# A change to a kernel

A Trainium2 kernel in Tile for eight cores. Each change is traced through the code before it is run; then its result is given, and at the end why.

## The reference

~~~python
import math
import jax, jax.numpy as jnp
from jax import lax
import numpy as np
D_MODEL = 1024
BATCH = 1
SEQ = 512
DEPTH = 1
DEC_BATCH = 1
DEC_SEQ = 512
PAST_LEN = 128
N_HEADS = 8
QK_NOPE_DIM = 128
QK_ROPE_DIM = 64
QK_HEAD_DIM = QK_NOPE_DIM + QK_ROPE_DIM
V_HEAD_DIM = 128
Q_LORA_RANK = 384
KV_LORA_RANK = 256
ATTN_WIDTH = N_HEADS * V_HEAD_DIM
CONV_WIDTH = D_MODEL
CONV_KERNEL = 31
CONV_PAD = (CONV_KERNEL - 1) // 2
ROPE_THETA = 10000.0
Q_BLOCK = 128
EPS = 1e-6
SPLIT_SIZES = (Q_LORA_RANK, KV_LORA_RANK, QK_ROPE_DIM, ATTN_WIDTH, 2 * CONV_WIDTH, CONV_WIDTH, D_MODEL, D_MODEL)
D_IN = Q_LORA_RANK + KV_LORA_RANK + QK_ROPE_DIM + ATTN_WIDTH + 2 * CONV_WIDTH + CONV_WIDTH + D_MODEL + D_MODEL
kernel_name = "hybrid_mla_conformer_gated_encoder"
def rms_norm(x, g):
    xf = x.astype(jnp.float32)
    y = xf * lax.rsqrt(jnp.mean(xf * xf, axis=-1, keepdims=True) + EPS) * g.astype(jnp.float32)
    return y.astype(x.dtype)
def layer_norm(x, g, b):
    xf = x.astype(jnp.float32)
    mu = jnp.mean(xf, axis=-1, keepdims=True)
    var = jnp.mean(jnp.square(xf - mu), axis=-1, keepdims=True)
    y = (xf - mu) * lax.rsqrt(var + EPS) * g.astype(jnp.float32) + b.astype(jnp.float32)
    return y.astype(x.dtype)
def split_columns(p):
    outs = []
    off = 0
    for n in SPLIT_SIZES:
        outs.append(p[..., off:off + n])
        off += n
    return outs
def rope_tables(seq_len, dtype):
    half = QK_ROPE_DIM // 2
    inv_freq = 1.0 / (ROPE_THETA ** (jnp.arange(half, dtype=jnp.float32) / half))
    ang = jnp.arange(seq_len, dtype=jnp.float32)[:, None] * inv_freq[None, :]
    return jnp.cos(ang).astype(dtype)[None, :, None, :], jnp.sin(ang).astype(dtype)[None, :, None, :]
def apply_rope(x, cos, sin):
    x1, x2 = x[..., :QK_ROPE_DIM // 2], x[..., QK_ROPE_DIM // 2:]
    return jnp.concatenate([x1 * cos - x2 * sin, x2 * cos + x1 * sin], axis=-1)
def blocked_attention(q, k, v):
    B, S, H, dh = q.shape
    nb = S // Q_BLOCK
    scale = 1.0 / math.sqrt(QK_HEAD_DIM)
    qb = jnp.transpose(q.reshape(B, nb, Q_BLOCK, H, dh), (1, 0, 2, 3, 4))
    def one_block(qi):
        s = jnp.einsum('bqhd,bkhd->bhqk', qi, k).astype(jnp.float32) * scale
        p = jax.nn.softmax(s, axis=-1).astype(v.dtype)
        return jnp.einsum('bhqk,bkhd->bqhd', p, v)
    o = lax.map(one_block, qb)
    return jnp.transpose(o, (1, 0, 2, 3, 4)).reshape(B, S, H * V_HEAD_DIM)
def hybrid_layer(x, norm_g, w_in, q_lora_g, w_uq, kv_lora_g, w_ukv, q_head_g, k_head_g, w_o_attn,
                 dw_kernel, dw_bias, conv_ln_g, conv_ln_b, w_pw2, w_out):
    B, S, _ = x.shape
    h = rms_norm(x, norm_g)
    proj = jnp.einsum('bsd,de->bse', h, w_in)
    c_q, c_kv, k_rope, gate_a, conv_in, gate_c, mg_a, mg_c = split_columns(proj)
    q = jnp.einsum('bsr,re->bse', rms_norm(c_q, q_lora_g), w_uq).reshape(B, S, N_HEADS, QK_HEAD_DIM)
    kv = jnp.einsum('bsr,re->bse', rms_norm(c_kv, kv_lora_g), w_ukv).reshape(B, S, N_HEADS, QK_NOPE_DIM + V_HEAD_DIM)
    k_nope, v = kv[..., :QK_NOPE_DIM], kv[..., QK_NOPE_DIM:]
    k_rope_h = jnp.broadcast_to(k_rope[:, :, None, :], (B, S, N_HEADS, QK_ROPE_DIM))
    k = jnp.concatenate([k_nope, k_rope_h], axis=-1)
    q = rms_norm(q, q_head_g)
    k = rms_norm(k, k_head_g)
    cos, sin = rope_tables(S, x.dtype)
    q = jnp.concatenate([q[..., :QK_NOPE_DIM], apply_rope(q[..., QK_NOPE_DIM:], cos, sin)], axis=-1)
    k = jnp.concatenate([k[..., :QK_NOPE_DIM], apply_rope(k[..., QK_NOPE_DIM:], cos, sin)], axis=-1)
    attn = blocked_attention(q, k, v)
    y_a = jnp.einsum('bse,ed->bsd', attn * jax.nn.silu(gate_a), w_o_attn)
    u = conv_in[..., :CONV_WIDTH] * jax.nn.sigmoid(conv_in[..., CONV_WIDTH:])
    kern = dw_kernel.astype(u.dtype)[:, None, :]
    u = lax.conv_general_dilated(u, kern, window_strides=(1,), padding=[(CONV_PAD, CONV_PAD)],
                                 dimension_numbers=('NWC', 'WIO', 'NWC'),
                                 feature_group_count=CONV_WIDTH) + dw_bias
    u = jax.nn.silu(layer_norm(u, conv_ln_g, conv_ln_b)) * jax.nn.silu(gate_c)
    y_c = jnp.einsum('bsc,cd->bsd', u, w_pw2)
    merged = jax.nn.sigmoid(mg_a) * y_a + jax.nn.sigmoid(mg_c) * y_c
    return x + jnp.einsum('bsd,de->bse', merged, w_out)
def setup_float32(seed: int = 0) -> dict:
    key = jax.random.key(0)
    ks = jax.random.split(key, 20)
    f32 = jnp.float32
    def w(k, shape, fan_in):
        return jax.random.normal(k, shape, f32) * (fan_in ** -0.5)
    def gain(k, shape):
        return 1.0 + 0.02 * jax.random.normal(k, shape, f32)
    return {
        "x_prompt": jax.random.normal(ks[0], (BATCH, SEQ, D_MODEL), f32),
        "x_sample": jax.random.normal(ks[1], (DEC_BATCH, DEC_SEQ, D_MODEL), f32),
        "norm_g": gain(ks[2], (DEPTH, D_MODEL)),
        "w_in": w(ks[3], (DEPTH, D_MODEL, D_IN), D_MODEL),
        "q_lora_g": gain(ks[4], (DEPTH, Q_LORA_RANK)),
        "w_uq": w(ks[5], (DEPTH, Q_LORA_RANK, N_HEADS * QK_HEAD_DIM), Q_LORA_RANK),
        "kv_lora_g": gain(ks[6], (DEPTH, KV_LORA_RANK)),
        "w_ukv": w(ks[7], (DEPTH, KV_LORA_RANK, N_HEADS * (QK_NOPE_DIM + V_HEAD_DIM)), KV_LORA_RANK),
        "q_head_g": gain(ks[8], (DEPTH, QK_HEAD_DIM)),
        "k_head_g": gain(ks[9], (DEPTH, QK_HEAD_DIM)),
        "w_o_attn": w(ks[10], (DEPTH, ATTN_WIDTH, D_MODEL), ATTN_WIDTH),
        "dw_kernel": w(ks[11], (DEPTH, CONV_KERNEL, CONV_WIDTH), CONV_KERNEL),
        "dw_bias": 0.02 * jax.random.normal(ks[12], (DEPTH, CONV_WIDTH), f32),
        "conv_ln_g": gain(ks[13], (DEPTH, CONV_WIDTH)),
        "conv_ln_b": 0.02 * jax.random.normal(ks[14], (DEPTH, CONV_WIDTH), f32),
        "w_pw2": w(ks[15], (DEPTH, CONV_WIDTH, D_MODEL), CONV_WIDTH),
        "w_out": w(ks[16], (DEPTH, D_MODEL, D_MODEL), D_MODEL),
    }
def reference_float32(x_prompt, x_sample, norm_g, w_in, q_lora_g, w_uq, kv_lora_g, w_ukv, q_head_g, k_head_g,
              w_o_attn, dw_kernel, dw_bias, conv_ln_g, conv_ln_b, w_pw2, w_out):
    y_prompt = x_prompt
    y_sample = x_sample
    for l in range(DEPTH):
        layer_args = (norm_g[l], w_in[l], q_lora_g[l], w_uq[l], kv_lora_g[l], w_ukv[l], q_head_g[l], k_head_g[l],
                      w_o_attn[l], dw_kernel[l], dw_bias[l], conv_ln_g[l], conv_ln_b[l], w_pw2[l], w_out[l])
        y_prompt = hybrid_layer(y_prompt, *layer_args)
        y_sample = hybrid_layer(y_sample, *layer_args)
    return (y_prompt, y_sample)
_drawn_inputs = setup_float32
def setup_float32(seed=0):
    import zlib
    import numpy as np
    out = dict(_drawn_inputs(seed))
    spreads = {}
    factors = {'norm_g': 8.0,
     'q_lora_g': 8.0,
     'kv_lora_g': 8.0,
     'q_head_g': 8.0,
     'k_head_g': 8.0,
     'dw_bias': 25.884,
     'conv_ln_g': 37.222,
     'conv_ln_b': 38.838}
    for name, (base, spread) in spreads.items():
        noise = np.random.default_rng([zlib.crc32(name.encode()), seed]).standard_normal(out[name].shape)
        drawn = base * np.exp(spread * noise) if base else spread * noise
        out[name] = __import__('jax').numpy.asarray(drawn.astype(out[name].dtype))
    for name, factor in factors.items():
        out[name] = (out[name] * factor).astype(out[name].dtype)
    return out
def setup_inputs():
    return {k: jnp.asarray(v).astype(jnp.bfloat16) for k, v in setup_float32(0).items()}
def reference(**inputs):
    out = reference_float32(**{k: v.astype(jnp.float32) for k, v in inputs.items()})
    return jax.tree.map(lambda v: v.astype(jnp.bfloat16), out)
~~~

## The kernel

This version passes the check below.

~~~python
import contextlib
import math
import numpy as np
import ml_dtypes
import concourse.bass as bass
from concourse.libnrt import PhysicalAddress, get_dma_mask_from_physical, physical_to_logical_core_id
from concourse import mybir
BF = mybir.dt.bfloat16
F32 = mybir.dt.float32
F16 = mybir.dt.float16
I32 = mybir.dt.int32
AF = mybir.ActivationFunctionType
OP = mybir.AluOpType
AX = mybir.AxisListType
ABH = ("core_a", "core_b", "hbm")
GROUPS = [list(range(8))]
EPS = 1e-6
def input_shard_spec():
    return {
        "x_prompt": (None, ABH, None),
        "x_sample": (None, ABH, None),
        "w_uq": (None, None, ABH),
        "w_ukv": (None, None, ABH),
        "dw_kernel": (None, None, ABH),
        "dw_bias": (None, ABH),
    }
def _consts():
    b = ml_dtypes.bfloat16
    mask = np.zeros((128, 32), np.float32)
    for p in range(128):
        mask[p, p % 32] = 0.5
    sel = np.zeros((32, 4, 8), np.float32)
    for s in range(4):
        for i in range(8):
            sel[4 * i + s, s, i] = 1.0
    selp = np.zeros((128, 32), np.float32)
    selp[:32] = sel.reshape(32, 32)
    cb = np.concatenate([mask, selp], axis=1).astype(b)
    half = 32
    inv = 1.0 / (10000.0 ** (np.arange(half, dtype=np.float32) / np.float32(half)))
    ang = np.arange(512, dtype=np.float32)[None, :] * inv.astype(np.float32)[:, None]
    c, s = np.cos(ang).astype(np.float32), np.sin(ang).astype(np.float32)
    ct = np.concatenate([c, c, -s, s], axis=0).astype(np.float32)
    return cb, ct
def kernel(tc, ins, outs):
    nc = tc.nc
    cb_np, ct_np = _consts()
    cb_d = nc.inline_tensor(cb_np, name="cb_const")
    ct_d = nc.inline_tensor(ct_np, name="ct_const")
    w_in = ins["w_in"]
    E = mybir.EngineType
    with tc.sbuf_pool(name="sb", bufs=1) as sb, tc.psum_pool(name="ps", bufs=8) as psp, tc.sbuf_pool(name="tf", bufs=4) as tf, tc.sbuf_pool(name="ab", bufs=3) as ab:
        with contextlib.ExitStack() as order:
            order.enter_context(tc.manual_schedule(engines={E.PE, E.SP, E.DVE, E.Activation}))
            _body(tc, nc, ins, outs, w_in, cb_d, ct_d, sb, psp, tf, ab)
def _body(tc, nc, ins, outs, w_in, cb_d, ct_d, sb, psp, tf, ab):
    def T(name, shape, dt=BF, tag=None):
        return sb.tile(shape, dt, name=name, tag=tag or name)
    def F(name, shape):
        return tf.tile(shape, F32, name=name, tag="f")
    def PS(name):
        return psp.tile([128, 512], F32, name=name, tag="b")
    mm = nc.tensor.matmul
    sp, act, dve, pool = nc.sync, nc.scalar, nc.vector, nc.gpsimd
    wz = T("wz", [128, 512], tag="junk")
    dve.memset(wz[:], 0.0)
    wps = PS("wps")
    for _ in range(10):
        mm(wps[:], lhsT=wz[:, 0:128], rhs=wz[:], start=True, stop=True)
    xt = T("xt", [128, 1024])
    sp.dma_start(out=xt[0:64, :], in_=ins["x_prompt"][0])
    act.dma_start(out=xt[64:128, :], in_=ins["x_sample"][0])
    identt = T("identt", [128, 128])
    pool.memset(identt[:], 0.0)
    pool.affine_select(out=identt[:], in_=identt[:], compare_op=OP.not_equal, fill=1.0, base=0, pattern=[[-1, 128]], channel_multiplier=1)
    ident = identt[:]
    gn = T("gn", [8, 128])
    act.dma_start(out=gn[:], in_=ins["norm_g"][0].rearrange("(c p) -> c p", p=128))
    cb = T("cb", [128, 64])
    mask = cb[:, 0:32]
    sel = cb[0:32, 32:64]
    wlat = [T(f"wlat{h}", [128, 4, 768], tag=f"R{h}") for h in range(2)]
    for h in range(4):
        sp.dma_start(
            out=wlat[h // 2][:, 2 * (h % 2) : 2 * (h % 2) + 2, 0:704],
            in_=w_in[0, h * 256 : h * 256 + 256, 0:704].rearrange("(c p) e -> p c e", p=128),
        )
    dwk = T("dwk", [32, 128])
    dve.memset(dwk[:], 0.0)
    gl = T("gl", [5, 128])
    pool.dma_start(out=gl[0:3, :], in_=ins["q_lora_g"][0].rearrange("(c p) -> c p", p=128))
    pool.dma_start(out=gl[3:5, :], in_=ins["kv_lora_g"][0].rearrange("(c p) -> c p", p=128))
    pool.dma_start(out=dwk[0:31, :], in_=ins["dw_kernel"][0])
    gr = T("gr", [2, 128])
    for i, g in enumerate(("q_head_g", "k_head_g")):
        pool.dma_start(out=gr[i : i + 1, 0:64], in_=ins[g][0][128:192].unsqueeze(0))
    gh = T("gh", [19, 128])
    for i, g in enumerate(("q_head_g", "k_head_g")):
        pool.dma_start(out=gh[i : i + 1, :], in_=ins[g][0][0:128].unsqueeze(0))
    pool.dma_start(out=gh[2:3, :], in_=ins["dw_bias"][0].rearrange("(c p) -> c p", p=128))
    pid = nc.sync.partition_id()
    def load_cols(t, col, n):
        sp.dma_start(out=t[:], in_=w_in[0, :, bass.ds(col, n)].rearrange("(c p) e -> p c e", p=128))
    wca = T("wca", [128, 8, 128])
    wcb = T("wcb", [128, 8, 128])
    load_cols(wcb, pid * 128 + 2752, 128)
    sp.dma_start(out=cb[:], in_=cb_d[:, :])
    sp.dma_start(out=gh[3:11, :], in_=ins["conv_ln_g"][0].rearrange("(c p) -> c p", p=128))
    sp.dma_start(out=gh[11:19, :], in_=ins["conv_ln_b"][0].rearrange("(c p) -> c p", p=128))
    eps1 = T("eps1", [128, 1], F32)
    dve.memset(eps1[:], EPS)
    warm = T("warm", [128, 1], F32)
    act.activation(warm[:], eps1[:], AF.Sqrt)
    ones = T("ones", [128, 128])
    dve.memset(ones[:], 1.0)
    halfm = T("halfm", [128, 128])
    dve.memset(halfm[:], 0.5)
    eps192 = T("eps192", [128, 1], F32)
    dve.memset(eps192[:], 192.0 * EPS)
    junk = T("junk2", [128, 1024], tag="sqkn")
    ssx = T("ssx", [128, 1], F32)
    ssx2 = T("ssx2", [128, 1], F32)
    act.activation(junk[:, 0:512], xt[:, 0:512], AF.Square, accum_out=ssx[:])
    dve.scalar_tensor_tensor(out=junk[:, 512:1024], in0=xt[:, 512:1024], scalar=1.0, in1=xt[:, 512:1024], op0=OP.mult, op1=OP.mult, accum_out=ssx2[:])
    ssx3 = T("ssx3", [128, 1], F32)
    dve.tensor_scalar(ssx3[:], ssx2[:], 1.0 / 1024, EPS, op0=OP.mult, op1=OP.add)
    stdx = T("stdx", [128, 1], F32)
    act.activation(stdx[:], ssx[:], AF.Sqrt, scale=1.0 / 1024, bias=ssx3[:])
    rx = T("rx", [128, 1], F32)
    dve.reciprocal(rx[:], stdx[:])
    dx = T("dx", [128, 128])
    dve.tensor_scalar(dx[:], ident, rx[:], None, op0=OP.mult)
    for h in range(2):
        act.copy(wlat[h][:, :, 704:736], wlat[h][:, :, 672:704])
        act.copy(wlat[h][:, :, 736:768], wlat[h][:, :, 640:672])
    hown = [T(f"hown{b}", [128, 2, 128]) for b in range(4)]
    hall = [T(f"hall{b}", [128, 2, 8, 128]) for b in range(4)]
    Gn = T("Gn", [128, 8], F32)
    gps = PS("gps")
    tps = [PS(f"tp{b}") for b in range(4)]
    for b in range(4):
        tp = tps[b]
        for c in range(2):
            k = 2 * b + c
            mm(tp[:, c * 128 : c * 128 + 128], lhsT=xt[:, k * 128 : k * 128 + 128], rhs=dx[:], start=True, stop=True)
        if b == 0:
            mm(gps[:, 0:8], lhsT=gn[:], rhs=ident[0:8, 0:8], start=True, stop=True)
            dve.tensor_copy(Gn[:], gps[:, 0:8])
        dve.tensor_tensor(
            out=hown[b][:], in0=tp[:, 0:256].rearrange("p (c t) -> p c t", c=2),
            in1=Gn[:, 2 * b : 2 * b + 2].unsqueeze(2).to_broadcast([128, 2, 128]), op=OP.mult)
        if b == 0:
            dve.tensor_copy(wca[0:1, 0, 0:1], hown[0][0:1, 0, 0:1])
            upad = T("upad", [128, 2, 544])
            dve.memset(upad[:], 0.0)
    load_cols(wca, pid * 128 + 1728, 128)
    with tc.collective(replica_groups=GROUPS, shared_outs=[h[:] for h in hall], sems=4, stream="h") as cc:
        incs = [cc.remote_dma_broadcast_einops(hall[b][:], hown[b][:], remote_sem=cc.sems[b], repeat="R p c t -> S p c R t") for b in range(4)]
        for b in range(4):
            cc.wait_inc(cc.sems[b], incs[b], acquire=[hall[b][:]])
    wga = T("wga", [128, 8, 128])
    wukv = T("wukv", [128, 2, 256])
    wuq = T("wuq", [128, 3, 256])
    ct = T("ct", [128, 512], F32)
    wgc = T("wgc", [128, 8, 128])
    wmg = [T(f"wmg{k}", [128, 8, 128]) for k in range(2)]
    dve.tensor_copy(wga[0:1, 0, 0:1], hown[3][0:1, 0, 0:1])
    load_cols(wga, pid * 128 + 704, 128)
    sp.dma_start(out=wukv[:], in_=ins["w_ukv"][0].rearrange("(c p) e -> p c e", p=128))
    glp = PS("glp")
    lq, lk, stL = PS("lq"), PS("lk"), PS("stL")
    sqL = T("sqL", [128, 5, 128])
    dve.tensor_copy(gr[:, 64:96], gr[:, 32:64])
    dve.tensor_copy(gr[:, 96:128], gr[:, 0:32])
    stdL = T("stdL", [128, 2, 128], F32)
    rL = T("rL", [128, 2, 128], F32)
    lat = [T("latk", [128, 3, 128]), T("latq", [128, 3, 128])]
    la = [T("lak", [128, 8, 3, 128], tag="R2"), T("laq", [128, 8, 3, 128], tag="R3")]
    def latmm(pt, base, h):
        for c in range(4 * h, 4 * h + 4):
            for b in range(3):
                mm(pt[:, b * 128 : b * 128 + 128],
                   lhsT=wlat[h][:, c % 4, base + b * 128 : base + b * 128 + 128],
                   rhs=hown[c // 2][:, c % 2, :], start=c == 0 and b == 0, stop=c == 7 and b == 2)
    latmm(lk, 384, 0)
    latmm(lq, 0, 0)
    latmm(lk, 384, 1)
    act.activation(sqL[:, 3:5, :], lk[:, 0:256], AF.Square)
    act.copy(lat[0][:, 2, :], lk[:, 256:384])
    latmm(lq, 0, 1)
    mm(glp[:, 0:5], lhsT=gl[:], rhs=ident[0:5, 0:5], start=True, stop=True)
    GL = T("GL", [128, 5], F32)
    dve.tensor_copy(GL[:], glp[:, 0:5])
    act.activation(sqL[:, 0:3, :], lq[:, 0:384], AF.Square)
    for b in range(2):
        mm(stL[:, 128:256], lhsT=ones[:], rhs=sqL[:, 3 + b, :], start=b == 0, stop=b == 1)
    act.activation(stdL[:, 1, :], stL[:, 128:256], AF.Sqrt, scale=1.0 / 256, bias=eps1[:])
    dve.reciprocal(rL[:, 1, :], stdL[:, 1, :])
    for b in range(2):
        dve.scalar_tensor_tensor(
            out=lat[0][:, b, :], in0=lk[:, b * 128 : b * 128 + 128], scalar=GL[:, 3 + b : 4 + b],
            in1=rL[:, 1, :], op0=OP.mult, op1=OP.mult)
    dve.tensor_copy(wuq[0:1, 0, 0:1], lat[0][0:1, 0, 0:1])
    sp.dma_start(out=wuq[:, :, 0:192], in_=ins["w_uq"][0].rearrange("(c p) e -> p c e", p=128))
    pa = [PS(f"pa{h}") for h in range(2)]
    pb = [PS(f"pb{h}") for h in range(2)]
    def convmm(b, ws=(0, 1)):
        for i in ws:
            w, pp = ((wcb, pb), (wca, pa))[i]
            for c in (2 * b, 2 * b + 1):
                for h in range(2):
                    mm(pp[h][:], lhsT=w[:, c, :], rhs=hall[b][:, c % 2, 4 * h : 4 * h + 4, :], start=c == 0, stop=c == 7)
    convmm(0, (0,))
    for b in range(3):
        mm(stL[:, 0:128], lhsT=ones[:], rhs=sqL[:, b, :], start=b == 0, stop=b == 2)
    kps = PS("kps")
    mm(kps[:, 32:34], lhsT=gr[:], rhs=ident[0:2, 0:2], start=True, stop=True)
    mm(kps[:, 64:83], lhsT=gh[:], rhs=ident[0:19, 0:19], start=True, stop=True)
    GR = T("GR", [128, 2], F32)
    dve.tensor_copy(GR[:], kps[:, 32:34])
    GH = T("GH", [128, 19], F32)
    dve.tensor_copy(GH[:], kps[:, 64:83])
    gqk = T("gqk", [128, 1], F32)
    dve.tensor_mul(gqk[:], GH[:, 0:1], GH[:, 1:2])
    bias_c = GH[:, 2:3]
    dve.tensor_scalar(GH[:, 3:19], GH[:, 3:19], 0.25, None, op0=OP.mult)
    kpt = PS("kpt")
    for s in range(4):
        for j in range(4):
            mm(kpt[32 * s : 32 * s + 32, j * 8 : j * 8 + 8], lhsT=dwk[:, 32 * j : 32 * j + 32], rhs=sel[:, s * 8 : s * 8 + 8],
               start=True, stop=True, tile_position=(0, 32 * s))
    kcol = T("kcol", [128, 32])
    dve.tensor_copy(kcol[:], kpt[:, 0:32])
    convmm(0, (1,))
    act.activation(stdL[:, 0, :], stL[:, 0:128], AF.Sqrt, scale=1.0 / 384, bias=eps1[:])
    dve.reciprocal(rL[:, 0, :], stdL[:, 0, :])
    for b in range(3):
        dve.scalar_tensor_tensor(
            out=lat[1][:, b, :], in0=lq[:, b * 128 : b * 128 + 128], scalar=GL[:, b : b + 1],
            in1=rL[:, 0, :], op0=OP.mult, op1=OP.mult)
    f2 = lambda ap: ap.rearrange("p b t -> p (b t)")
    with tc.collective(replica_groups=GROUPS, shared_outs=[t[:] for t in la], sems=2, stream="lat") as cc:
        incs = [cc.remote_dma_broadcast_einops(
            la[i][:].rearrange("p r b t -> p r (b t)"), f2(lat[i][:]), remote_sem=cc.sems[i], repeat="R p f -> S p R f") for i in range(2)]
        for i in range(2):
            cc.wait_inc(cc.sems[i], incs[i], acquire=[la[i][:]])
    convmm(1)
    convmm(2)
    dve.tensor_copy(ct[0:1, 0:1], hown[3][0:1, 0, 0:1])
    sp.dma_start(out=ct[:], in_=ct_d[:, :])
    Wt = T("Wt", [128, 32, 32])
    dve.tensor_tensor(
        out=Wt[:], in0=kcol[:].unsqueeze(2).to_broadcast([128, 32, 32]),
        in1=mask.unsqueeze(1).to_broadcast([128, 32, 32]), op=OP.mult)
    convmm(3)
    tb = F("tb", [128, 2, 512])
    for h in range(2):
        act.activation(tb[:, h, :], pb[h][:], AF.Tanh, scale=0.5)
    v4 = lambda ap, s: ap.rearrange("p (r s t) -> p r s t", r=4, s=2)[:, :, s, :]
    for s in range(2):
        for h in range(2):
            dve.scalar_tensor_tensor(
                out=upad[:, s, 15 + 256 * h : 15 + 256 * h + 256].rearrange("p (r t) -> p r t", r=4),
                in0=v4(tb[:, h, :], s), scalar=1.0, in1=v4(pa[h][:], s), op0=OP.add, op1=OP.mult)
    U = T("U", [128, 4, 2, 540])
    for j in range(4):
        for s in range(4):
            eng = sp if s < 2 else pool
            eng.dma_start(out=U[32 * s : 32 * s + 32, j, :, :], in_=upad[32 * j : 32 * j + 32, :, s : s + 540])
    Tq = T("Tq", [128, 512], F32)
    Tk = T("Tk", [128, 512], F32)
    ga = T("ga", [128, 1024])
    pg = [PS(f"pg{h}") for h in range(2)]
    def gamm(h, cs=range(8)):
        for c in cs:
            mm(pg[h][:], lhsT=wga[:, c, :], rhs=hall[c // 2][:, c % 2, 4 * h : 4 * h + 4, :], start=c == 0, stop=c == 7)
    tga = F("tga", [128, 2, 512])
    def gatn(h):
        act.activation(tga[:, h, :], pg[h][:], AF.Tanh, scale=0.5)
    def gael(h):
        dve.scalar_tensor_tensor(out=ga[:, h * 512 : h * 512 + 512], in0=tga[:, h, :], scalar=1.0, in1=pg[h][:], op0=OP.add, op1=OP.mult)
    gamm(0)
    gcs = T("gcs", [128, 8, 128])
    gc = T("gc", [128, 8, 128])
    mgs = T("mgs", [128, 8, 2, 128], F16)
    mg = T("mg", [128, 8, 2, 128], F16)
    gp = {}
    def gmm(w, key, h, cs):
        if (key, h) not in gp:
            gp[(key, h)] = PS(f"pm{key}_{h}")
        for c in cs:
            mm(gp[(key, h)][:], lhsT=w[:, c, :], rhs=hall[c // 2][:, c % 2, 4 * h : 4 * h + 4, :], start=c == 0, stop=c == 7)
    def gcunit(h):
        gmm(wgc, "c", h, range(8))
        pp = gp[("c", h)]
        t = ab.tile([128, 512], F32, name="gt", tag="gt")
        act.activation(t[:], pp[:], AF.Tanh, scale=0.5)
        if h:
            att_s(2)
            ln1()
            ln2(0)
            ln2(1)
            return t, pp
        gcel(h, t, pp)
    def gcel(h, t, pp):
        dve.scalar_tensor_tensor(out=f2(gcs[:, 4 * h : 4 * h + 4, :]), in0=t[:], scalar=1.0, in1=pp[:], op0=OP.add, op1=OP.mult)
    def mghalf(n):
        k, h, q = n // 4, n // 2 % 2, n % 2
        gmm(wmg[k], f"m{k}", h, range(4 * q, 4 * q + 4))
    def mga(n):
        k, h = n // 2, n % 2
        act.activation(mgs[:, 4 * h : 4 * h + 4, k, :], gp[(f"m{k}", h)][:].rearrange("p (r t) -> p r t", r=4), AF.Tanh, scale=0.5)
    def gcsend():
        with tc.collective(replica_groups=GROUPS, shared_outs=[gc[:]], sems=1, stream="gc") as cc:
            n = cc.remote_dma_broadcast_einops(gc[:], gcs[:], remote_sem=cc.sems[0], rearrange="R p S f -> S p R f")
            cc.wait_inc(cc.sems[0], n, acquire=[gc[:]])
    def mgsend():
        with tc.collective(replica_groups=GROUPS, shared_outs=[mg[:]], sems=1, stream="mg") as cc:
            n = cc.remote_dma_broadcast_einops(
                mg[:].rearrange("p r b t -> p r (b t)"), mgs[:].rearrange("p r b t -> p r (b t)"),
                remote_sem=cc.sems[0], rearrange="R p S f -> S p R f")
            cc.wait_inc(cc.sems[0], n, acquire=[mg[:]])
    cvs = T("cvs", [128, 8, 2, 64])
    cvr = T("cvr", [128, 8, 128])
    cvp = {}
    def dwconv(s, ts=range(8)):
        if s not in cvp:
            cvp[s] = PS(f"cv{s}")
        cv = cvp[s]
        for i in ts:
            for j in range(4):
                mm(cv[32 * j : 32 * j + 32, :], lhsT=Wt[:, j * 8 + i, :], rhs=U[:, j, s, 4 * i : 4 * i + 512],
                   start=i == 0, stop=i == 7, tile_position=(0, 32 * j))
        if 7 not in ts:
            return
        dve.tensor_scalar(cvs[:, :, s, :], cv[:].rearrange("p (r t) -> p r t", r=8), bias_c, None, op0=OP.add)
    def cvsend():
        with tc.collective(replica_groups=GROUPS, shared_outs=[cvr[:]], sems=1, stream="cv") as cc:
            n = cc.remote_dma_broadcast_einops(
                cvr[:], cvs[:].rearrange("p r s t -> p r (s t)"), remote_sem=cc.sems[0], rearrange="R p S f -> S p R f")
            cc.wait_inc(cc.sems[0], n, acquire=[cvr[:]])
    kn = T("kn", [128, 2, 512])
    kr = T("kr", [128, 2, 512])
    qn = T("qn", [128, 2, 512])
    qr = T("qr", [128, 2, 512])
    V = T("V", [128, 2, 4, 128])
    kA = T("kA", [128, 2, 512])
    kAs = T("kAs", [128, 2, 512])
    rks = T("rks", [128, 8], F32)
    rkd = nc.dram_tensor("rk_scratch", [1024], F32, kind="Internal")
    sqkr = T("sqkr", [128, 2, 512])
    sqkn = T("sqkn", [128, 2, 512])
    sqq = T("sqq", [128, 2, 512])
    sqr = T("sqr", [128, 2, 512])
    rk = F("rk", [128, 2, 512])
    v3 = lambda ap: ap.rearrange("p (r t) -> p r t", r=8)
    lkv = lambda b, s: la[0][:, :, b, s * 64 : s * 64 + 64]
    lqv = lambda b, s: la[1][:, :, b, s * 64 : s * 64 + 64]
    for s in range(2):
        act.activation(v3(sqkr[:, s, :]), lkv(2, s), AF.Square)
    gatn(0)
    gael(0)
    pk = {}
    qs = PS("qs")
    for s in range(2):
        pk[s] = PS(f"pk{s}")
        for c in range(2):
            mm(v3(pk[s][:]), lhsT=wukv[:, c, 0:128], rhs=lkv(c, s), start=c == 0, stop=c == 1)
        act.activation(sqkn[:, s, :], pk[s][:], AF.Square)
    dve.tensor_copy(wuq[:, :, 192:224], wuq[:, :, 160:192])
    dve.tensor_copy(wuq[:, :, 224:256], wuq[:, :, 128:160])
    dve.tensor_scalar(Tk[:], ct[:], GR[:, 1:2], None, op0=OP.mult)
    dve.tensor_scalar(Tq[:], ct[:], GR[:, 0:1], None, op0=OP.mult)
    gamm(1, range(4))
    def qmm(s):
        pq = PS(f"pq{s}")
        for c in range(3):
            mm(v3(pq[:]), lhsT=wuq[:, c, 0:128], rhs=lqv(c, s), start=c == 0, stop=c == 2)
        act.activation(sqq[:, s, :], pq[:], AF.Square)
        act.activation(qn[:, s, :], pq[:], AF.Copy, scale=gqk[:])
        pqr = PS(f"pqr{s}")
        for c in range(3):
            mm(v3(pqr[:]), lhsT=wuq[:, c, 128:256], rhs=lqv(c, s), start=c == 0, stop=c == 2)
        act.activation(sqr[:, s, :], pqr[:], AF.Square)
        dve.tensor_tensor(out=qr[:, s, :], in0=pqr[:], in1=Tq[:], op=OP.mult)
    def stats(base, sa, sbb):
        for s in range(2):
            for b in range(4):
                col = base + s * 4 + b
                mm(qs[:, col : col + 1], lhsT=sa[:, s, b * 128 : b * 128 + 128], rhs=ones[:, 0:1], start=True, stop=False)
                mm(qs[:, col : col + 1], lhsT=sbb[:, s, b * 128 : b * 128 + 128], rhs=halfm[:, 0:1], start=False, stop=True)
    ss8 = T("ss8", [128, 16], F32)
    rst8 = T("rst8", [128, 16], F32)
    u8 = T("u8", [128, 16], F32)
    sclq = rst8[:, 0:8]
    def newton8(o):
        v, r, u = ss8[:, o : o + 8], rst8[:, o : o + 8], u8[:, o : o + 8]
        dve.tensor_scalar(v, qs[:, o : o + 8], 192.0 * EPS, None, op0=OP.add)
        dve.tensor_scalar(r.bitcast(I32), v.bitcast(I32), -0.5, 1597463007.0, op0=OP.mult, op1=OP.add)
        for _ in range(2):
            dve.scalar_tensor_tensor(out=u, in0=r, scalar=-0.5, in1=v, op0=OP.mult, op1=OP.mult)
            dve.tensor_mul(u, u, r)
            dve.scalar_tensor_tensor(out=r, in0=u, scalar=1.5, in1=r, op0=OP.add, op1=OP.mult)
    R192 = math.sqrt(192.0)
    stats(8, sqkn, sqkr)
    gamm(1, range(4, 8))
    gatn(1)
    newton8(8)
    dve.tensor_scalar(rks[:], rst8[:, 8:16], R192, None, op0=OP.mult)
    sp.dma_start(out=rkd[:].rearrange("(b t) -> t b", t=128), in_=rks[:])
    def kAmul(s):
        dve.tensor_tensor(out=v3(kA[:, s, :]), in0=lkv(2, s), in1=v3(Tk[:]), op=OP.mult)
        for h in range(2):
            sp.dma_start(out=kAs[64 * h : 64 * h + 64, s, :], in_=kA[64 * (1 - h) : 64 * (1 - h) + 64, s, :])
    kAmul(0)
    kAmul(1)
    for s in range(2):
        sp.dma_start(out=rk[:, s, :], in_=rkd[512 * s : 512 * s + 512].unsqueeze(0).to_broadcast([128, 512]))
    load_cols(wgc, pid * 128 + 3776, 128)
    for k in range(2):
        load_cols(wmg[k], pid * 128 + 4800 + 1024 * k, 128)
    qmm(0)
    gael(1)
    qmm(1)
    def kfin(s):
        dve.tensor_add(kA[:, s, :], kA[:, s, :], kAs[:, s, :])
        dve.tensor_tensor(out=kn[:, s, :], in0=pk[s][:], in1=rk[:, s, :], op=OP.mult)
        dve.tensor_tensor(out=kr[:, s, :], in0=kA[:, s, :], in1=rk[:, s, :], op=OP.mult)
    def vmm(s):
        pv = PS(f"pv{s}")
        for kc in range(4):
            for c in range(2):
                for h in range(2):
                    mm(pv[64 * h : 64 * h + 64, kc * 128 : kc * 128 + 128], lhsT=la[0][:, 2 * kc + h, c, s * 64 : s * 64 + 64],
                       rhs=wukv[:, c, 128:256], start=c == 0, stop=c == 1, tile_position=(0, 64 * h))
        act.copy(V[:, s, :, :], pv[:])
    ats = [T(f"ats{s}", [128, 8, 64]) for s in range(2)]
    PTt, Pt, St, dgt, smt, nbt = {}, {}, {}, {}, {}, {}
    def att_s(i):
        s, b = divmod(i, 4)
        St[i] = S = PS(f"S{i}")
        mm(S[:], lhsT=qn[:, s, b * 128 : b * 128 + 128], rhs=kn[:, s, :], start=True, stop=False)
        mm(S[:], lhsT=qr[:, s, b * 128 : b * 128 + 128], rhs=kr[:, s, :], start=False, stop=True)
        mx = ab.tile([128, 1], F32, name="mx", tag="mx")
        dve.reduce_max(mx[:], S[:], axis=AX.X)
        nb = ab.tile([128, 1], F32, name="nb", tag="nb")
        dve.tensor_scalar(nb[:], mx[:], sclq[:, i : i + 1], -1.0, op0=OP.mult, op1=OP.mult)
        nbt[i] = nb
    def att_e(i):
        S, nb = St[i], nbt[i]
        P = ab.tile([128, 512], BF, name="P", tag="P")
        sm = ab.tile([128, 1], F32, name="sm", tag="sm")
        act.activation(P[:], S[:], AF.Exp, bias=nb[:], scale=sclq[:, i : i + 1], accum_out=sm[:])
        Pt[i], smt[i] = P, sm
    def att_d(i):
        rs = ab.tile([128, 1], F32, name="rs", tag="rs")
        dve.reciprocal(rs[:], smt[i][:])
        dg = ab.tile([128, 128], BF, name="dg", tag="dg")
        dve.tensor_scalar(dg[:], ident, rs[:], 0.5, op0=OP.mult, op1=OP.mult)
        dgt[i] = dg
    def att_t(i, eng):
        s, b = divmod(i, 4)
        if b == 0:
            PTt[s] = T(f"PT{s}", [128, 4, 512], tag=("PT0", "U")[s])
        pt = PS(f"pt{i}")
        for kc in range(4):
            mm(pt[:, kc * 128 : kc * 128 + 128], lhsT=Pt[i][:, kc * 128 : kc * 128 + 128], rhs=dgt[i][:], start=True, stop=True)
        o, ii = PTt[s][:, :, b * 128 : b * 128 + 128], pt[:].rearrange("p (k q) -> p k q", k=4)
        if eng is act:
            act.copy(o, ii)
        else:
            dve.tensor_copy(o, ii)
    def att_v(s):
        po = PS(f"po{s}")
        for kc in range(4):
            mm(po[:], lhsT=V[:, s, kc, :], rhs=PTt[s][:, kc, :], start=kc == 0, stop=kc == 3)
        return po
    def att_o(s, po):
        dve.tensor_tensor(
            out=ats[s][:], in0=po[:].rearrange("p (r t) -> p r t", r=8),
            in1=ga[:].rearrange("p (r s t) -> p r s t", r=8, s=2)[:, :, s, :], op=OP.mult)
    kfin(0)
    dwconv(0, range(0, 3))
    stats(0, sqq, sqr)
    newton8(0)
    dwconv(0, range(3, 8))
    dwconv(1)
    cvsend()
    vmm(0)
    att_s(0)
    att_e(0)
    wpw = T("wpw", [128, 8, 1024])
    wo = T("wo", [128, 8, 1024])
    wout = [T(f"wout{b}", [128, 2, 1024], tag=f"R{b}") for b in range(4)]
    def late(t, name, flag):
        for h in range(2):
            dve.tensor_copy(t[0:1, 4 * h, 0:1], flag)
        for h in range(2):
            sp.dma_start(out=t[:, 4 * h : 4 * h + 4, :], in_=ins[name][0, h * 512 : h * 512 + 512, :].rearrange("(c p) e -> p c e", p=128))
    late(wpw, "w_pw2", cvs[0:1, 0, 1, 0:1])
    xc = T("xc", [128, 8, 128], tag="sqkn")
    z = T("z", [128, 8, 128], tag="sqq")
    zw = T("zw", [128, 1024], tag="sqr")
    cvo = T("cvo", [128, 8, 128], tag="sqkr")
    mex = T("mex", [128, 256])
    sqc = T("sqc", [128, 8, 128], tag="junk")
    lns = T("lns", [128, 6], F32)
    lhl = T("lhl", [128, 2])
    zt = F("zt", [128, 8, 128])
    st = {}
    def ln0():
        act.activation(sqc[:], cvr[:], AF.Square)
    def ln1():
        st["pln"] = pln = PS("pln")
        for k, t in enumerate((cvr, sqc)):
            for r in range(8):
                mm(pln[:, k : k + 1], lhsT=t[:, r, :], rhs=ones[:, 0:1], start=r == 0, stop=r == 7)
    def ln2(part):
        pln = st["pln"]
        mean, nv, y, u = [lns[:, k : k + 1] for k in range(4)]
        if part == 0:
            dve.tensor_scalar(mean, pln[:, 0:1], 1.0 / 1024, None, op0=OP.mult)
            dve.scalar_tensor_tensor(out=nv, in0=mean, scalar=0.5, in1=mean, op0=OP.mult, op1=OP.mult)
            dve.scalar_tensor_tensor(out=nv, in0=pln[:, 1:2], scalar=-0.5 / 1024, in1=nv, op0=OP.mult, op1=OP.add)
        elif part == 1:
            dve.tensor_copy(lhl[:, 0:1], mean)
            dve.tensor_scalar(nv, nv, 0.0, -0.5 * EPS, op0=OP.min, op1=OP.add)
            dve.tensor_scalar(y.bitcast(I32), nv.bitcast(I32), -0.5, 519526879.0, op0=OP.mult, op1=OP.add)
        else:
            o = lhl[:, 1:2] if part == 3 else y
            dve.scalar_tensor_tensor(out=u, in0=y, scalar=y, in1=nv, op0=OP.mult, op1=OP.mult)
            dve.scalar_tensor_tensor(out=o, in0=u, scalar=1.5, in1=y, op0=OP.add, op1=OP.mult)
    def ln3():
        plb = PS("plb")
        for k in range(2):
            mm(plb[:, k * 128 : k * 128 + 128], lhsT=lhl[:, k : k + 1].to_broadcast([128, 128]), rhs=ident, start=True, stop=True)
        dve.tensor_copy(mex[:], plb[:, 0:256])
    def ln4(k):
        dve.tensor_tensor(out=xc[:], in0=(cvr, xc)[k][:], in1=mex[:, k * 128 : k * 128 + 128].unsqueeze(1).to_broadcast([128, 8, 128]), op=(OP.subtract, OP.mult)[k])
    def ln5(rs):
        for r in rs:
            (pool if r >= 5 else dve).tensor_scalar(z[:, r, :], xc[:, r, :], GH[:, 3 + r : 4 + r], GH[:, 11 + r : 12 + r], op0=OP.mult, op1=OP.add)
    def ln5b(h):
        act.activation(zt[:, 4 * h : 4 * h + 4, :], z[:, 4 * h : 4 * h + 4, :], AF.Tanh, scale=2.0)
    def ln6():
        dve.scalar_tensor_tensor(out=zw[:], in0=f2(zt[:]), scalar=1.0, in1=f2(z[:]), op0=OP.add, op1=OP.mult)
    def ln7():
        dve.tensor_tensor(out=f2(cvo[:]), in0=zw[:], in1=f2(gc[:]), op=OP.mult)
    t1 = T("t1", [128, 8, 128], F32)
    atr = [T(f"atr{s}", [128, 8, 64]) for s in range(2)]
    merged = [T(f"merged{s}", [128, 8, 64]) for s in range(2)]
    xres = [T(f"xres{s}", [128, 512]) for s in range(2)]
    yct = {}
    def yc(hb, ms=range(4)):
        if hb not in yct:
            yct[hb] = PS(f"yc{hb}")
        yp = yct[hb]
        for m in ms:
            mb = hb * 4 + m
            for c in range(8):
                mm(yp[:, m * 128 : m * 128 + 128], lhsT=wpw[:, c, mb * 128 : mb * 128 + 128], rhs=cvo[:, c, :], start=c == 0, stop=c == 7)
        if 3 not in ms:
            return
        dve.scalar_tensor_tensor(
            out=t1[:, 4 * hb : 4 * hb + 4, :], in0=mg[:, 4 * hb : 4 * hb + 4, 1, :], scalar=1.0,
            in1=yp[:].rearrange("p (m t) -> p m t", m=4), op0=OP.add, op1=OP.mult)
    def atsend(s):
        with tc.collective(replica_groups=GROUPS, shared_outs=[atr[s][:]], sems=1, stream=f"at{s}") as cc:
            n = cc.remote_dma_broadcast_einops(
                atr[s][:], ats[s][:], remote_sem=cc.sems[0], rearrange="R p S f -> S p R f")
            cc.wait_inc(cc.sems[0], n, acquire=[atr[s][:]])
    def ya(s, hbs=range(2)):
        for hb in hbs:
            t2 = F("t2", [128, 4, 64])
            n = 2 if s and hb else 4
            for m in range(0, 4, n):
                yp = PS(f"ya{s}{hb}{m}")
                for i in range(n):
                    mb = hb * 4 + m + i
                    for c in range(8):
                        mm(yp[:, i * 64 : i * 64 + 64], lhsT=wo[:, c, mb * 128 : mb * 128 + 128], rhs=atr[s][:, c, :], start=c == 0, stop=c == 7)
                dve.scalar_tensor_tensor(
                    out=t2[:, m : m + n, :], in0=mg[:, 4 * hb + m : 4 * hb + m + n, 0, s * 64 : s * 64 + 64], scalar=1.0,
                    in1=yp[:, 0 : n * 64].rearrange("p (m t) -> p m t", m=n), op0=OP.add, op1=OP.mult)
                dve.tensor_add(merged[s][:, 4 * hb + m : 4 * hb + m + n, :], t1[:, 4 * hb + m : 4 * hb + m + n, s * 64 : s * 64 + 64], t2[:, m : m + n, :])
    fin = [[T(f"fin{s}{n}", [128, 256]) for n in range(2)] for s in range(2)]
    fall = [[T(f"fall{s}{n}", [128, 8, 256], tag=f"hall{2 * s + n}") for n in range(2)] for s in range(2)]
    fps = {}
    def outmm(s, n, q):
        if (s, n) not in fps:
            fps[(s, n)] = PS(f"fp{s}{n}")
        fp = fps[(s, n)]
        for c in range(4 * q, 4 * q + 4):
            for h in range(2):
                mm(fp[64 * h : 64 * h + 64, 0:256], lhsT=merged[s][:, c, :], rhs=wout[c // 2][:, c % 2, h * 512 + n * 256 : h * 512 + n * 256 + 256],
                   start=c == 0, stop=c == 7, tile_position=(0, 64 * h))
        if q:
            dve.scalar_tensor_tensor(out=fin[s][n][:], in0=fp[:, 0:256], scalar=0.5, in1=xres[s][:, n * 256 : n * 256 + 256], op0=OP.mult, op1=OP.add)
    def outsend():
        pieces = [(s, n) for s in range(2) for n in range(2)]
        flat = [fall[s][n][:] for s, n in pieces]
        with tc.collective(replica_groups=GROUPS, shared_outs=flat, sems=4, stream="out") as cc:
            for arm in tc.SwitchCoreId([mybir.EngineType.Pool, mybir.EngineType.SP, mybir.EngineType.Activation], n=256):
                phys = int(arm) % 128
                me = arm.logical % 8
                chip = {physical_to_logical_core_id(p, arm.node_id_4): p for p in range(phys - phys % 8, phys - phys % 8 + 8)}
                root = chip[arm.logical - me]
                dst = PhysicalAddress.from_phys(root, node_id=arm.node_id_4)
                if me:
                    for k, (s, n) in enumerate(pieces):
                        cc.remote_dma(
                            fall[s][n][:, me, :], fin[s][n][:], remote_sem=cc.sems[k], pid=dst.pnc, routing_id=dst.rid,
                            dma_engine_mask=get_dma_mask_from_physical(phys, root))
                else:
                    cc.wait_entry_barrier(synchronizes=flat)
                    total = sum(get_dma_mask_from_physical(p, root).bit_count() for p in chip.values() if p != root)
                    for k, (s, n) in enumerate(pieces):
                        cc.wait_inc(cc.sems[k], total, acquire=[fall[s][n][:]])
                    for s, n in pieces:
                        rows = outs[s][0].rearrange("(r t) d -> t r d", t=64)
                        for h in range(2):
                            cols = slice(h * 512 + n * 256, h * 512 + n * 256 + 256)
                            pool.dma_start(out=rows[:, 0, cols], in_=fin[s][n][h * 64 : h * 64 + 64, :])
                            (act if s and h else sp).dma_start(out=rows[:, 1:8, cols], in_=fall[s][n][h * 64 : h * 64 + 64, 1:8, :])
    att_s(1)
    att_e(1)
    att_d(0)
    att_d(1)
    gcunit(0)
    kfin(1)
    vmm(1)
    ln0()
    def step(i, hook=None):
        if i + 1 < 8:
            att_d(i + 1)
        if i + 2 < 8:
            att_s(i + 2)
        if hook:
            hook()
        att_t(i, act)
        if i + 2 < 8:
            att_e(i + 2)
    gc1 = gcunit(1)
    att_t(0, act)
    att_e(2)
    def loadwout(b, flag):
        dve.tensor_copy(wout[b][0:1, 0, 0:1], flag)
        sp.dma_start(out=wout[b][:], in_=ins["w_out"][0, b * 256 : b * 256 + 256, :].rearrange("(c p) e -> p c e", p=128))
    mghalf(0)
    def h1():
        ln2(2)
        gcel(1, *gc1)
        ln2(3)
    step(1, h1)
    gcsend()
    late(wo, "w_o_attn", gcs[0:1, 7, 0:1])
    mghalf(1)
    step(2)
    mga(0)
    mghalf(2)
    ln3()
    ln4(0)
    step(3, lambda: ln4(1))
    ln5(range(0, 8))
    loadwout(0, mgs[0:1, 0, 0, 0:1])
    loadwout(1, mgs[0:1, 0, 0, 0:1])
    mghalf(3)
    mga(1)
    mghalf(4)
    po0 = att_v(0)
    ln5b(0)
    ln5b(1)
    def h4():
        ln6()
        ln7()
        att_o(0, po0)
    step(4, h4)
    atsend(0)
    mghalf(5)
    mga(2)
    att_d(6)
    att_s(7)
    att_t(5, act)
    att_e(7)
    mghalf(6)
    mghalf(7)
    mga(3)
    yc(0, (0, 1))
    step(6)
    mgsend()
    loadwout(2, mgs[0:1, 7, 1, 0:1])
    loadwout(3, mgs[0:1, 7, 1, 0:1])
    for s in range(2):
        dve.tensor_copy(xres[s][0:1, 0:1], mgs[0:1, 7, 1, 0:1])
        for h in range(2):
            sp.dma_start(out=xres[s][64 * h : 64 * h + 64, :], in_=ins[("x_prompt", "x_sample")[s]][0, :, h * 512 : h * 512 + 512])
    yc(0, (2, 3))
    yc(1)
    step(7)
    ya(0, (0,))
    att_o(1, att_v(1))
    atsend(1)
    ya(0, (1,))
    outmm(0, 0, 0)
    outmm(0, 1, 0)
    outmm(0, 0, 1)
    outmm(0, 1, 1)
    ya(1)
    outmm(1, 0, 0)
    outmm(1, 0, 1)
    outmm(1, 1, 0)
    outmm(1, 1, 1)
    outsend()
~~~

## The check

Each version is built for the chip and then run in the instruction-level simulator with its race detector on. The run must end, and the outputs must be finite and agree with the reference within bounds. A version can fail by a data race, a semaphore race, a deadlock, NaN or inf, wrong values, a read of memory that it has not written, or a refusal by the build. The simulator fills memory that was never written with NaN and refuses most reads of bytes that still belong to an earlier tile. Tile gives a tile its slot at its first write; tiles of one tag take their slots in the order in which the code first writes them, while other ready work may be reordered; a deadlock over slots is found when the kernel is built.

## Change 1, to the kernel above

~~~diff
--- before.py
+++ after.py
@@ -216,6 +216,9 @@
     kps = PS("kps")
     mm(kps[:, 32:34], lhsT=gr[:], rhs=ident[0:2, 0:2], start=True, stop=True)
     mm(kps[:, 64:83], lhsT=gh[:], rhs=ident[0:19, 0:19], start=True, stop=True)
+    mm(kps[:, 96:128], lhsT=dwk[:], rhs=ident[0:32, 0:32], start=True, stop=True)
+    taps = T("taps", [128, 3], F32)
+    dve.tensor_copy(taps[:], kps[:, 124:127])
     GR = T("GR", [128, 2], F32)
     dve.tensor_copy(GR[:], kps[:, 32:34])
     GH = T("GH", [128, 19], F32)
@@ -263,10 +266,19 @@
                 out=upad[:, s, 15 + 256 * h : 15 + 256 * h + 256].rearrange("p (r t) -> p r t", r=4),
                 in0=v4(tb[:, h, :], s), scalar=1.0, in1=v4(pa[h][:], s), op0=OP.add, op1=OP.mult)
     U = T("U", [128, 4, 2, 540])
+    ckv = T("ckv", [128, 2, 2, 512])
+    pool.tensor_copy(ckv[:, 0, :, :].rearrange("p b (r t) -> p b r t", r=8), la[0][:, :, 0:2, 0:64].rearrange("p r b t -> p b r t"))
     for j in range(4):
         for s in range(4):
             eng = sp if s < 2 else pool
             eng.dma_start(out=U[32 * s : 32 * s + 32, j, :, :], in_=upad[32 * j : 32 * j + 32, :, s : s + 540])
+    prod = [T(f"prod{s}", [128, 3, 512], F32, tag=f"R{s}") for s in range(2)]
+    acc = T("acc", [128, 2, 512], F32, tag="t1")
+    def tap(s, k):
+        act.activation(prod[s][:, k, :], upad[:, s, 28 + k : 540 + k], AF.Copy, scale=taps[:, k : k + 1])
+    def tapsum(s):
+        pool.tensor_add(acc[:, s, :], prod[s][:, 0, :], prod[s][:, 1, :])
+        pool.tensor_add(acc[:, s, :], acc[:, s, :], prod[s][:, 2, :])
     Tq = T("Tq", [128, 512], F32)
     Tk = T("Tk", [128, 512], F32)
     ga = T("ga", [128, 1024])
@@ -323,17 +335,19 @@
     cvs = T("cvs", [128, 8, 2, 64])
     cvr = T("cvr", [128, 8, 128])
     cvp = {}
-    def dwconv(s, ts=range(8)):
+    def dwconv(s, ts=range(7)):
         if s not in cvp:
             cvp[s] = PS(f"cv{s}")
         cv = cvp[s]
         for i in ts:
             for j in range(4):
                 mm(cv[32 * j : 32 * j + 32, :], lhsT=Wt[:, j * 8 + i, :], rhs=U[:, j, s, 4 * i : 4 * i + 512],
-                   start=i == 0, stop=i == 7, tile_position=(0, 32 * j))
-        if 7 not in ts:
+                   start=i == 0, stop=i == 6, tile_position=(0, 32 * j))
+        if 6 not in ts:
             return
-        dve.tensor_scalar(cvs[:, :, s, :], cv[:].rearrange("p (r t) -> p r t", r=8), bias_c, None, op0=OP.add)
+        dve.scalar_tensor_tensor(
+            out=cvs[:, :, s, :], in0=cv[:].rearrange("p (r t) -> p r t", r=8), scalar=bias_c,
+            in1=acc[:, s, :].rearrange("p (r t) -> p r t", r=8), op0=OP.add, op1=OP.add)
     def cvsend():
         with tc.collective(replica_groups=GROUPS, shared_outs=[cvr[:]], sems=1, stream="cv") as cc:
             n = cc.remote_dma_broadcast_einops(
@@ -358,6 +372,7 @@
     lqv = lambda b, s: la[1][:, :, b, s * 64 : s * 64 + 64]
     for s in range(2):
         act.activation(v3(sqkr[:, s, :]), lkv(2, s), AF.Square)
+    tap(0, 0)
     gatn(0)
     gael(0)
     pk = {}
@@ -367,6 +382,10 @@
         for c in range(2):
             mm(v3(pk[s][:]), lhsT=wukv[:, c, 0:128], rhs=lkv(c, s), start=c == 0, stop=c == 1)
         act.activation(sqkn[:, s, :], pk[s][:], AF.Square)
+    tap(0, 1)
+    tap(0, 2)
+    tap(1, 0)
+    tapsum(0)
     dve.tensor_copy(wuq[:, :, 192:224], wuq[:, :, 160:192])
     dve.tensor_copy(wuq[:, :, 224:256], wuq[:, :, 128:160])
     dve.tensor_scalar(Tk[:], ct[:], GR[:, 1:2], None, op0=OP.mult)
@@ -422,6 +441,10 @@
     qmm(0)
     gael(1)
     qmm(1)
+    tap(1, 1)
+    tap(1, 2)
+    tapsum(1)
+    pool.tensor_copy(ckv[:, 1, :, :].rearrange("p b (r t) -> p b r t", r=8), la[0][:, :, 0:2, 64:128].rearrange("p r b t -> p b r t"))
     def kfin(s):
         dve.tensor_add(kA[:, s, :], kA[:, s, :], kAs[:, s, :])
         dve.tensor_tensor(out=kn[:, s, :], in0=pk[s][:], in1=rk[:, s, :], op=OP.mult)
@@ -430,9 +453,8 @@
         pv = PS(f"pv{s}")
         for kc in range(4):
             for c in range(2):
-                for h in range(2):
-                    mm(pv[64 * h : 64 * h + 64, kc * 128 : kc * 128 + 128], lhsT=la[0][:, 2 * kc + h, c, s * 64 : s * 64 + 64],
-                       rhs=wukv[:, c, 128:256], start=c == 0, stop=c == 1, tile_position=(0, 64 * h))
+                mm(pv[:, kc * 128 : kc * 128 + 128], lhsT=ckv[:, s, c, kc * 128 : kc * 128 + 128],
+                   rhs=wukv[:, c, 128:256], start=c == 0, stop=c == 1)
         act.copy(V[:, s, :, :], pv[:])
     ats = [T(f"ats{s}", [128, 8, 64]) for s in range(2)]
     PTt, Pt, St, dgt, smt, nbt = {}, {}, {}, {}, {}, {}
@@ -461,7 +483,7 @@
     def att_t(i, eng):
         s, b = divmod(i, 4)
         if b == 0:
-            PTt[s] = T(f"PT{s}", [128, 4, 512], tag=("PT0", "U")[s])
+            PTt[s] = T(f"PT{s}", [128, 4, 512], tag=("ckv", "U")[s])
         pt = PS(f"pt{i}")
         for kc in range(4):
             mm(pt[:, kc * 128 : kc * 128 + 128], lhsT=Pt[i][:, kc * 128 : kc * 128 + 128], rhs=dgt[i][:], start=True, stop=True)
@@ -483,7 +505,7 @@
     dwconv(0, range(0, 3))
     stats(0, sqq, sqr)
     newton8(0)
-    dwconv(0, range(3, 8))
+    dwconv(0, range(3, 7))
     dwconv(1)
     cvsend()
     vmm(0)
~~~

### Trace

1. The hunks, in order:
 - A third matmul into PSUM tile `kps`, columns 96:128, and a new fp32 tile `taps` [128,3] copied from columns 124:127.
 - New tile `ckv` [128,2,2,512] bf16, half 0 filled on Pool from `la[0]`. New `prod` tiles, fp32 [128,3,512], on tags `R0`/`R1`. New `acc` fp32 [128,2,512] on tag `t1`. Helpers `tap` and `tapsum`.
 - `dwconv` runs i = 0..6 instead of 0..7, and its evacuation adds `acc`.
 - `tap`/`tapsum` calls on the Activation and Pool queues, and a Pool copy filling `ckv` half 1.
 - `vmm` uses one full-width matmul from `ckv` instead of two 64-column tiles from `la[0]`.
 - `PT0` moves to tag `ckv`, and the last `dwconv(0, ...)` range ends at 7.

2. The tap matmul. `lhsT=dwk[:]` is [32,128] and `rhs=ident[0:32, 0:32]`, so the product is [128,32] with column k equal to `dwk` row k, that is, tap k per channel. Columns 124:127 are k = 28, 29, 30. Row 31 was zeroed by `dve.memset(dwk[:], 0.0)`. The three matmuls in `kps` each start and stop at once on disjoint columns. By the Trainium skill's PSUM page, a later start clears written bits but not data, so the earlier columns survive. The reads of `kps` are DVE copies following those matmuls, and Tile orders accesses within one tile's bank. This part holds.

3. Which taps were removed? `sel[4 * i + s, s, i] = 1.0` makes `kcol[32s+p, j*8+i]` = tap 4i+s of channel 32j+p. With i = 0, taps 0..3; i = 3, taps 12..15; i = 6, taps 24..27. The removed i = 7 held 28, 29, 30 and the zero row 31. So the replacement set is exactly right, and `start=i == 0, stop=i == 6` closes the group. The split call `range(0, 3)` returns early because 6 is not in it, and `range(3, 7)` evacuates.

4. Shift of each tap. U partition group s holds `upad[..., s : s + 540]` and is read at 4i, so tap k sees `upad[t + k]`. `tap` reads `upad[:, s, 28 + k : 540 + k]`; for k = 2 that is 30:542, within 544 columns that `dve.memset(upad[:], 0.0)` wrote. The shifts agree.

5. Scale of each tap. Do both routes weight the taps alike? `upad` is `(tanh + 1) * pa` from `scalar=1.0, ... op0=OP.add, op1=OP.mult`, with tanh taken at half the argument. That equals 2·sigmoid·a, twice the reference's u. The matmul route compensates: `mask[p, p % 32] = 0.5`, and `Wt` is `kcol` times `mask`. The new route takes `taps` from `dwk` through `ident`, whose fill is `fill=1.0`, so its weights are the raw taps. Next, `act.activation(prod..., AF.Copy, scale=taps[:, k : k + 1])` multiplies doubled u by the raw tap. `tapsum` only adds. The evacuation is (cv + `bias_c`) + acc, with no factor. So taps 28, 29, 30 enter at twice their weight.

6. Is the doubling absorbed later? The layer norm is applied to the summed convolution. It divides by a common scale only, whereas here three of 31 taps are doubled relative to 28 and to the bias. Tap weights share one distribution, so the added error is about sqrt(3/31), near 0.31 of the convolution's own spread. `conv_ln_g` is scaled by 37.222, so the conv branch carries the error strongly through `zw`, `cvo` and `yc` to the outputs. Nothing printed halves it.

7. Earlier failures: tags. `wlat[h]` is 4·768·2 = 6144 bytes; `prod` is 3·512·4 = 6144 bytes. `wlat` is last read in `latmm`, `prod` follows, and `wout` comes last with `loadwout`, matching first-write order. `acc` is 4096 bytes like `t1`, whose first write is in `yc`, after `dwconv(1)`. `ckv` is 2·2·512·2 = 4096 bytes, the same as `PT0`, whose first write is in `att_t(0)`, after `vmm(1)` has read `ckv`. Space growth is only the `taps` tile and its padding.

8. `ckv` contents. The Pool copy writes [p, b, r, t], so offset r·64+t; columns kc·128.. cover r = 2kc and 2kc+1, for kc = 0 and kc = 3 alike (r = 0,1 and r = 6,7). The old code put those on output partitions 0:64 and 64:128, so V's key order is unchanged. Both halves are written before `vmm(0)` and `vmm(1)` appear. Each kc's two matmuls run back to back, so the next group's clearing in that bank arrives after the former is finished.

9. Legality. The Pool work reads and writes only SBUF, with fp32 adds. The Activation scale is a [128,1] fp32 pointer. `scalar_tensor_tensor` has one PSUM tensor input, `cv`, and SBUF `acc`; the Trainium skill's limit of one PSUM tensor input per VectorE instruction is kept.

10. Deadlock. `acc` half 1 needs `tap(1, 2)`, which sits after `qmm(1)` on Activation; the DVE reader is in `dwconv(1)`, later in the code. Pool's `ckv` copies need only the `lat` collective, which needs `lat` tiles and not U. No added wait points forward. Each write to `prod` precedes its Pool read through Tile's tracked dependence.

11. Weighing: the new accesses appear ordered, legal and filled before use, while the missing factor 0.5 is certain on every schedule. The forecast is finite outputs that differ from the reference, because three convolution taps count double.

Verdict before the run: it gives wrong values (chance of passing: 3 in 100).

### Result

The version gave wrong values.

~~~text
AssertionError: relative error 2.420849e-01 > 2e-2
assert 0.24208485496065382 < 0.02
~~~

## Trying a fix

Step 5 found this fault: the relative error 2.420849e-01 against the bound 2e-2 is what taps 28, 29 and 30 at twice their weight leave in the outputs. `taps` lacks the 0.5 that `mask` gives `Wt`; halving once in the copy out of `kps` reaches both halves of `acc`.

~~~diff
--- before.py
+++ after.py
@@ -219,5 +219,5 @@
     mm(kps[:, 96:128], lhsT=dwk[:], rhs=ident[0:32, 0:32], start=True, stop=True)
     taps = T("taps", [128, 3], F32)
-    dve.tensor_copy(taps[:], kps[:, 124:127])
+    dve.tensor_scalar(taps[:], kps[:, 124:127], 0.5, None, op0=OP.mult)
     GR = T("GR", [128, 2], F32)
     dve.tensor_copy(GR[:], kps[:, 32:34])
~~~

With 0.5 in `taps`, each product is half a raw tap times the doubled u, the same weight as in the matmul route, so the three taps join the other 28 evenly. The patch keeps the instruction's engine, its one PSUM input and the tile size, so slots and order stay as they were. The failing run already ended without a race or NaN; a second numeric fault hidden under the first is the remaining risk, and a small one. Chance of passing: 95 in 100.

The patched version passed the check.

The pass confirms that the missing half was the whole gap between 2.420849e-01 and the bound, and that no second fault showed in the simulator; the patched version was not run on a chip. The patch cures the fault, adds no order and gives up no part of the change. Another place is the third `kps` matmul: `rhs=mask[0:32, :]` in place of the `ident` slice would yield halved taps.

## Why change 1 failed

The rule comes from the code: every path that consumes `upad`, which holds twice the reference's u, must carry a factor 0.5 before the sum meets `bias_c`. Before the change, all taps went through `Wt`, so `mask` supplied it for every one. A chip would compute the same wrong sums, since the fault is arithmetic and not timing (not run on a chip).

The trace in hindsight. Step 5 decided it: it compared the weights of the two routes and found the new one "with no factor". The recounts behind steps 3, 4 and 7 hold: i = 7 covers taps 28 to 31, with row 31 zero; `prod` and `wlat` are 6144 bytes each; `acc` and `t1` are 4096, as are `ckv` and `PT0`; the last tap reads columns 30 to 541 of 544. Step 6's "near 0.31" is sqrt(3/31) = 0.311, an estimate of the error in the convolution, not of the outputs' 0.242. The pass of the patched version bears out steps 7, 8 and 10 in the simulator on tag reuse, `ckv` order and queue deadlock; it settles nothing on a chip.

To carry over. When some terms of a sum move to a new path, trace every constant factor that the old path folded into its weights, here the 0.5 in `mask` that undoes the doubled `upad`, and check that the new path applies it too.
